# Two-layer transformer with three gated attention branches and a feed-forward network

A Trainium2 kernel in raw Bass, and a series of changes to it. Each change is traced through the code, then its result is given.

The kernel keeps the residual `h` in SBUF and runs `DEPTH` = 2 layers, each with three attention branches (`FOX`, `MLA`, `SWA`), their gates, an output projection and a feed-forward part. SP loads weight chunks of eight 128-column blocks into two `raw` buffers, and GpSimd splits each chunk into a high part `wh` and a low part `wl`. The PE takes blocks strictly in the order of `stream_plan` through `cur["b"]` (in its later loops through `pos["b"]`) and accumulates three products per block into the four PSUM tensors `ps`, while ScalarE and VectorE compute norms, softmax, gates and residuals. `schedule` builds one list of steps that the engines follow, and its `after` pairs name the counts that must be reached before a product may reuse a PSUM slot. Everything between engines, and dependent work on one engine, is ordered by `Signal` counts and plain semaphores.

## The inputs

The reference program's inputs, by name, type and shape:

~~~text
x: float32 [1, 512, 1024]
meta_tokens: float32 [16, 1024]
norm1_g: float32 [2, 1024]
w_in: float32 [2, 1024, 5800]
fox_forget_b: float32 [2, 8]
fox_q_g: float32 [2, 64]
fox_k_g: float32 [2, 64]
mla_q_a_g: float32 [2, 256]
mla_w_q_up: float32 [2, 256, 768]
mla_kv_a_g: float32 [2, 128]
mla_w_kv_up: float32 [2, 128, 1024]
mla_q_g: float32 [2, 96]
mla_k_g: float32 [2, 96]
swa_q_g: float32 [2, 64]
swa_k_g: float32 [2, 64]
swa_sinks: float32 [2, 8]
w_branch: float32 [2, 3, 512, 1024]
w_o: float32 [2, 1024, 1024]
norm2_g: float32 [2, 1024]
ffn_w_up: float32 [2, 1024, 5632]
ffn_conv_w: float32 [2, 3, 5632]
ffn_conv_b: float32 [2, 5632]
ffn_w_down: float32 [2, 2816, 1024]
~~~

## The kernel

This version passes the check below. Parts that the changes do not touch are left out, as marked.

~~~python
import concourse.bass as bass
import numpy as np
from concourse import mybir
F32 = mybir.dt.float32
F32R = mybir.dt.float32r
ALU = mybir.AluOpType
ACT = mybir.ActivationFunctionType
AX = mybir.AxisListType
P = 128
D = 1024
DEPTH = 2
SEQ = 512
META = 16
T = META + SEQ
TH = T // 2
KD = D // P
HEADS = 8
HD = 64
ROPE = 32
MQ = HD + ROPE
D_FF = 2816
FT = D_FF // P
EPS = 1e-6
NEG = -1.0e30
BRANCH_TILES = HEADS * HD // P
QTILES = 1 + SEQ // P
FOX, MLA, SWA = range(3)
BLK = 8
CW = BLK * P
RAW, SPLIT = 2, 4
OFF = np.cumsum([0, 512, 512, 512, 8, 256, 128, 32, 512, 128, 128])
O_FQ, O_FK, O_FV, O_FF, O_CQ, O_CKV, O_KR, O_SQ, O_SK, O_SV, O_GATE = (int(v) for v in OFF)
PC_N1, PC_N2 = 0, 8
PC_FQ, PC_FK, PC_QA, PC_KVA, PC_MQ, PC_MK, PC_SQ, PC_SK, PC_FB = 16, 17, 18, 20, 21, 22, 23, 24, 25
PC_SINK = 26
PC_CW = 34
PC_CB = PC_CW + 3 * 2 * FT
PC_ALL = PC_CB + 2 * FT
CC_ID, CC_ONE, CC_PAIR, CC_MASK, CC_CS, CC_ALL = 0, 128, 256, 384, 512, 512 + T
DW = META + 2 * P
DIST_AT = [0, META]
for _b in range(2, QTILES + 1):
    DIST_AT.append(DIST_AT[-1] + (META + P if _b == 2 else DW))
SQUARED = {"fq": P, "fk": P, "sq": P, "sk": P, "cq": P, "ckv": P, "mq": MQ, "mk": HD}
MEAN_OF = {"fq": HD, "fk": HD, "sq": HD, "sk": HD, "cq": 2 * P, "ckv": P, "mq": MQ, "mk": MQ}
FILL_SPAN = 0.7
SP_CQ = KD
SP_MERGED = SP_CQ + 3
SP_NORM2 = SP_MERGED + KD
SP_FFN = SP_NORM2 + KD
def stream_plan():
    b = []
    def tile(what, rows, m):
        b.extend((what, k, m) for k in range(rows))
    pad = [("pad", 0, 0)]
    b += [("ff", k, 0) for k in range(4)] + pad * 4 + [("ff", k, 0) for k in range(4, 8)] + pad * 4
    b += [("fv", k, m) for k in range(KD) for m in range(4)]
    for m in range(4):
        tile("fq", KD, m)
    for m in range(4):
        tile("fk", KD, m)
    for m in range(2):
        tile("cq", KD, m)
    tile("ckv", KD, 0)
    tile("kr", KD, 0)
    b += [("mv", 0, m) for m in range(4)]
    for h in range(HEADS):
        tile("mq", 2, h)
    for h in range(HEADS):
        tile("mk", 1, h)
    b += pad * 4
    gb = {}
    for br in (FOX, MLA, SWA):
        gb[br] = []
        for d in range(KD):
            gb[br] += [(f"g{br}", k, d) for k in range(KD)] + [(f"y{br}", k, d) for k in range(BRANCH_TILES)]
    n_mla = len(b)
    b += gb[FOX]
    b += [("sv", k, 0) for k in range(KD)]
    for m in range(4):
        tile("sq", KD, m)
    tile("sk", KD, 0)
    b += gb[MLA] + gb[SWA]
    for m in range(KD):
        tile("wo", KD, m)
    for f in range(FT):
        tile("up", KD, f)
        tile("up", KD, FT + f)
    for m in range(KD):
        tile("dn", FT, m)
        b += pad * 2
    assert len(b) % (BLK * 4) == 0
    return b
PLAN = stream_plan()
CHUNKS = len(PLAN) // BLK
def alibi_tables():
    i = np.arange(P)[:, None]
    out = []
    for b in range(1, QTILES):
# ... lines 100 to 106 left out
        if b == 1:
            band = band[:, P:]
        out.append(np.concatenate([meta, band], axis=1))
    m = np.arange(META)
    dm = np.zeros((P, META))
# ... lines 112 to 128 left out
class Signal:
    def __init__(self, nc, name, counts, before=0):
        self.sem = nc.alloc_semaphore(name)
        self.name, self.n = name, 0
        self.before = before
        self.per_layer = counts.get(name, 10 ** 5)
    def inc(self, ins, by=1):
        ins.then_inc(self.sem, by)
        self.n += by
        return self.n
    def skip(self, n):
        self.n += n
    def wait(self, eng, layer, n):
        eng.wait_ge(self.sem, layer * self.per_layer + (n + self.before))
# ... lines 143 to 161 left out
def schedule():
# ... lines 163 to 167 left out
    squares = {"n": 0, "mine": {}}
    def gemm(kind, m=0, stat=False):
        t = dict(kind=kind, m=m, g=tiles["n"], slot=None, stat=None)
        if stat:
            t["stat"] = stats["n"]
            stats["n"] += 1
        tiles["n"] += 1
        if kind in SQUARED:
            ring = "k" if kind == "mk" else "a"
            mine = squares["mine"].setdefault(ring, [])
            t["sqn"], t["par"] = squares["n"], len(mine) % 2
            squares["n"] += 1
            mine.append(t)
            t["prev"] = mine[-3] if len(mine) > 2 else None
        return t
    def attention(br, fillers):
        us = []
        for b in range(QTILES - 1, -1, -1):
            for h in range(HEADS):
                u = Unit(len(units), br, b, h)
                units.append(u)
                us.append(u)
        fill = list(fillers)
        pending = []
        weights = [0.0]
        for u in us:
            weights.append(weights[-1] + 0.5 + u.nk / 264)
        done = 0
        steps.append(("S", us[0]))
        for j, u in enumerate(us):
            if j + 1 < len(us):
                steps.append(("S", us[j + 1]))
            want = min(len(fill), int(len(fill) * weights[j + 1] / weights[-1] / FILL_SPAN + 1e-9))
            for p in range(len(u.parts)):
                u.part_ids.append(parts["n"])
                parts["n"] += 1
                steps.append(("T", u, p))
                if done < want:
                    steps.append(("gemm", gemm(*fill[done])))
                    done += 1
                steps.append(("PV", u, p))
            while done < want:
                steps.append(("gemm", gemm(*fill[done])))
                done += 1
            if u.h == HEADS - 1:
                steps.append(("O", u))
                pending.append(u)
                while pending and done == len(fill):
                    steps.append(("OT", pending.pop(0)))
        assert not pending
        steps.append(("end", br))
    def project(kinds):
        late = []
        for t in kinds:
            if t["kind"] == "mv":
                while late:
                    steps.append(("stat", late.pop(0)))
            steps.append(("gemm", t))
            if late:
                steps.append(("stat", late.pop(0)))
            if t["stat"] is not None:
                late.append(t)
        for t in late:
            steps.append(("stat", t))
    def gate_branch(br):
        out = []
        for d in range(KD):
            out += [("g", (br, d)), ("y", (br, d))]
        return out
    project([gemm("ff"), gemm("fv")] + [gemm("fq", m, True) for m in range(4)]
            + [gemm("fk", m, True) for m in range(4)])
    attention(FOX, [])
    a = [gemm("cq", 0), gemm("cq", 1, True), gemm("ckv", 0, True), gemm("kr")]
    a[1]["tiles"], a[2]["tiles"] = a[0:2], a[2:3]
    a += [gemm("mv")]
    a += [gemm("mq", h, True) for h in range(HEADS)] + [gemm("mk", h, True) for h in range(HEADS)]
    project(a)
    attention(MLA, gate_branch(FOX))
    project([gemm("sv")] + [gemm("sq", m, True) for m in range(4)] + [gemm("sk", 0, True)])
    attention(SWA, gate_branch(MLA))
    for t in gate_branch(SWA):
        steps.append(("gemm", gemm(*t)))
    steps.append(("merged", None))
    inside = False
    ring = 0
    for s in steps:
        if s[0] == "S":
            inside = True
        elif s[0] == "end":
            inside = False
            ring = 0
        elif s[0] == "gemm":
            t = s[1]
            if t["kind"] in ("fv", "mv", "sv"):
                t["slot"] = (0, 1, 2)
            elif inside:
                t["slot"] = (2,)
            else:
                t["slot"] = (ring % 3,)
                ring += 1
    last = {}
    for s in steps:
        if s[0] == "gemm":
            t = s[1]
            t["after"] = sorted({last[x] for x in t["slot"] if x in last})
            for x in t["slot"]:
                last[x] = t["g"]
    order = {"free": 0, "qkv": 0, "tmd": KD, "sgd": 0, "gmd": 0}
    freed = {}
    def frees(t, name, by=1):
        order[name] += by
        freed[t["g"]] = (name, order[name])
    for s in steps:
        if s[0] == "gemm":
            t = s[1]
            if t["kind"] in ("ff", "kr"):
                frees(t, "free")
            elif t["kind"] in ("fv", "mv", "sv"):
                frees(t, "qkv")
            elif t["kind"] == "g":
                frees(t, "sgd")
            elif t["kind"] == "y":
                frees(t, "gmd")
        elif s[0] == "stat":
            t = s[1]
            if t["kind"] == "mq":
                frees(t, "free")
                order["qkv"] += 1
            elif t["kind"] in ("cq", "ckv"):
                for x in t["tiles"]:
                    frees(x, "tmd")
            else:
                frees(t, "qkv")
    for s in steps:
        if s[0] == "gemm":
            latest = {}
            for name, count in (freed[g] for g in s[1]["after"]):
                latest[name] = max(count, latest.get(name, 0))
            s[1]["after"] = list(latest.items())
    n_free = order["free"]
    return steps, units, tiles["n"], stats["n"], n_free
def build(nc, W, H, PRM, CST, DIST, OUT, counts):
    steps, units, n_tiles, n_stats, n_free = schedule()
    at = [(nc.sbuf_base + 63) // 64 * 64]
    def sb(name, shape, dt=F32, offset=None):
        size = int(np.prod(shape[1:])) * 4
        if offset is None:
            offset = at[0]
            at[0] += (size + 31) // 32 * 32
        t = nc.alloc_sbuf_tensor_at(name, shape, dt, offset=offset)
        return t
    h = sb("h", [P, KD, T])
    xh = sb("xh", [P, KD, T], F32R)
    xl = sb("xl", [P, KD, T], F32R)
    raw = sb("raw", [P, RAW, CW])
    wh = [sb(f"wh{i}", [P, CW], F32R) for i in range(SPLIT)]
    wl = [sb(f"wl{i}", [P, CW], F32R) for i in range(SPLIT)]
    attn_at = at[0]
    qt = sb("qt", [P, HEADS, T])
    kt = sb("kt", [P, HEADS, T])
    v = sb("v", [P, QTILES, HEADS * HD])
    oth = sb("oth", [P, BRANCH_TILES, T], F32R)
    otl = sb("otl", [P, BRANCH_TILES, T], F32R)
# ... lines 331 to 381 left out
    ps = [nc.alloc_psum_tensor(f"ps{i}", [P, 1024], F32) for i in range(4)]
# ... lines 383 to 387 left out
    CENTRE = 512 - TH
    def full(slot):
        return ps[slot][:, CENTRE:CENTRE + T]
    def half(slot, j):
        return ps[slot][:, CENTRE + j * TH:CENTRE + (j + 1) * TH]
    def value_bank(tt):
        return ps[tt // 2][:, (tt % 2) * 512:(tt % 2) * 512 + 512]
    def S(name, before=0):
        s = Signal(nc, name, counts, before)
        signals.append(s)
        return s
    signals = []
    s_cst = nc.alloc_semaphore("constants_loaded")
    s_hin = nc.alloc_semaphore("input_loaded")
    s_prm = nc.alloc_semaphore("params_loaded")
    s_out = nc.alloc_semaphore("output_stored")
    s_raw = [nc.alloc_semaphore(f"chunk_loaded{i}") for i in range(RAW)]
    s_hi = nc.alloc_semaphore("chunk_high_part")
    s_w = nc.alloc_semaphore("chunk_split")
    s_start = nc.alloc_semaphore("chunk_started")
    s_ini = nc.alloc_semaphore("eps_set")
    s_dist = nc.alloc_semaphore("distances_loaded")
# ... lines 410 to 445 left out
    WO_TILES = KD
    UP_TILES = 2 * FT
# ... lines 448 to 473 left out
    for s in steps:
        if s[0] == "gemm" and s[1]["kind"] == "y":
            last_y[s[1]["m"][0]] = s[1]["g"]
    by_name = {"free": free, "qkv": qkv, "tmd": tmd, "sgd": sgd, "gmd": gmd}
    def tile_of(t, i):
        if isinstance(i, int):
            return t[:, i, :]
        return t[:, bass.ds(i, 1), :].rearrange("p a t -> p (a t)")
    block = nc.Block()
    with block as blk:
        @blk.sync
        def _(sp):
            def load(n, s):
                sp.dma_start(raw[:, s, :], W[n, :, :]).then_inc(s_raw[s], 16)
            for k in range(0, KD, 4):
                sp.dma_start(h[:, k:k + 4, :], H[:, k:k + 4, :]).then_inc(s_hin, 16)
            sp.dma_start(cst[:, :], CST[:, :]).then_inc(s_cst, 16)
            for s in range(RAW):
                load(s, s)
            with sp.Fori(RAW, DEPTH * CHUNKS - RAW + 1, RAW) as n:
                for s in range(RAW):
                    sp.wait_ge(s_w, n + (s + 1 - RAW))
                    load(n + s, s)
            for k in range(KD):
                hup.wait(sp, DEPTH - 1, WO_TILES + k + 1)
                sp.dma_start(OUT[:, k, :], h[:, k, META:T]).then_inc(s_out, 16)
            sp.wait_ge(s_out, 16 * KD)
        @blk.gpsimd
        def _(pool):
            def split(n, s):
                r = s % RAW
                nc.gpsimd.tensor_copy(wh[s][:, :], raw[:, r, :]).then_inc(s_hi, 1)
                pool.wait_ge(s_hi, n + 1)
                nc.gpsimd.tensor_tensor(wl[s][:, :], raw[:, r, :], wh[s][:, :].bitcast(F32),
                                        ALU.subtract).then_inc(s_w, 1)
            nc.gpsimd.memset(carrier[:, :], 0.0)
            for s in range(SPLIT):
                pool.wait_ge(s_raw[s % RAW], 16 * (s // RAW + 1))
                split(s, s)
            with pool.Fori(SPLIT, DEPTH * CHUNKS - SPLIT + 1, SPLIT) as n:
                for s in range(SPLIT):
                    pool.wait_ge(s_raw[s % RAW], n * (16 // RAW) + 16 * (s // RAW + 1))
                    pool.wait_ge(s_start, n + (s + 2 - SPLIT))
                    nc.gpsimd.tensor_tensor(carrier[:, 1:2], carrier[:, 0:1], carrier[:, 0:1], ALU.add)
                    split(n + s, s)
        @blk.scalar
        def _(act):
            def link(l, ins):
                ca.wait(act, l, ca.inc(ins))
            def split_high(l, count, out, in_):
                tmd.wait(act, l, count)
                thd.inc(nc.scalar.activation(out, in_, ACT.Copy))
            def rsqrt_guess(l, rows, n, stat):
                st.wait(act, l, stat + 1)
                if stat > 1:
                    rsd.wait(act, l, stat - 1)
                s_ = stat % 2
                link(l, nc.scalar.activation(y0[0:rows, s_, :], full(3)[0:rows, :], ACT.Ln,
                                             scale=1.0 / n, bias=gts[0:rows, 2:3]))
                nc.scalar.activation(ms[0:rows, s_, :], full(3)[0:rows, :], ACT.Identity,
                                     scale=1.0 / n, bias=gts[0:rows, 2:3])
                y0d.inc(nc.scalar.activation(y0[0:rows, s_, :], y0[0:rows, s_, :], ACT.Exp, scale=-0.5))
# ... lines 536 to 542 left out
            with act.Fori(0, DEPTH) as l:
                def norm_input(which):
                    rsqrt_guess(l, P, D, stat_norm[which])
                    for k in range(KD):
                        split_high(l, split_norm[which] + k + 1, xh[:, k, :], tmp[:, k % 2, :])
# ... lines 548 to 624 left out
                def square_residual(base, i, par):
                    hup.wait(act, l, i + (base + 1))
                    ssd.wait(act, l, i + (base - 1))
                    hsd.inc(nc.scalar.activation(hsq[:, par, :], tile_of(h, i), ACT.Square))
# ... lines 629 to 644 left out
                for s_, n_ in ((cvd, 4), (sid, 2), (thd, 2)):
                    s_.skip(n_ * (FT // 2 - 1))
                xld.wait(act, l, SP_FFN + FT)
                act.dma_start(prm[:, :], PRM[l + 1, :, :]).then_inc(s_prm, 16)
                with act.Fori(0, KD - 3, 4) as m:
# ... lines 650 to 654 left out
        def _(pe):
            pe.wait_ge(s_cst, 16)
            with pe.Fori(0, DEPTH) as l:
                cur = {"b": 0}
                def block_at(c, i, chunk_no):
                    if i == 0:
                        pe.wait_ge(s_w, chunk_no + 1)
                        cur["fresh"] = True
                    a = i * P
                    return wh[c][:, a:a + P], wl[c][:, a:a + P]
                def issued(ins):
                    if cur.get("fresh"):
                        ins.then_inc(s_start, 1)
                        cur["fresh"] = False
                def take():
                    b = cur["b"]
                    cur["b"] += 1
                    c = b // BLK
                    return block_at(c % SPLIT, b % BLK, l * CHUNKS + c)
                def take_padded():
                    if cur["b"] % BLK == BLK // 2:
                        cur["b"] += BLK // 2
                    return take()
                def rows_out(slot, blocks, xhi, xlo, nk):
                    ins = None
                    for k in range(nk):
                        a_hi, a_lo = blocks()
                        for j in range(2):
                            sl = slice(j * TH, (j + 1) * TH)
                            a = nc.tensor.matmul(half(slot, j), a_hi, xhi(k)[:, sl], start=(k == 0), stop=False)
                            issued(a)
                            nc.tensor.matmul(half(slot, j), a_hi, xlo(k)[:, sl], start=False, stop=False)
                        for j in range(2):
                            sl = slice(j * TH, (j + 1) * TH)
                            ins = nc.tensor.matmul(half(slot, j), a_lo, xhi(k)[:, sl], start=False, stop=(k == nk - 1))
                    return ins
                def tok(tt):
                    return slice(0, P) if tt == 0 else slice(META + (tt - 1) * P, META + tt * P)
                def tokens_out(xhi, xlo, nk, width):
                    ins = None
                    for k in range(nk):
                        nb_ = width // P
                        first = take()
                        b0 = cur["b"] - 1
                        for _ in range(nb_ - 1):
                            cur["b"] += 1
                        c = (b0 // BLK) % SPLIT
                        a = (b0 % BLK) * P
                        whi, wlo = wh[c][:, a:a + width], wl[c][:, a:a + width]
                        for tt in range(QTILES):
                            o = value_bank(tt)[:, 0:width]
                            i0 = nc.tensor.matmul(o, xhi(k)[:, tok(tt)], whi, start=(k == 0), stop=False)
                            issued(i0)
                            nc.tensor.matmul(o, xhi(k)[:, tok(tt)], wlo, start=False, stop=False)
                            ins = nc.tensor.matmul(o, xlo(k)[:, tok(tt)], whi, start=False, stop=(k == nk - 1))
                    return ins
                def xk(t):
                    return lambda k: t[:, k, :]
                def stat(rhs, lhs, rows, first=True, last=True):
                    for j in range(2):
                        ins = nc.tensor.matmul(half(3, j), lhs[0:rows, :], rhs[0:rows, j * TH:(j + 1) * TH],
                                               start=first, stop=last)
                    return ins
                def norm_stat(which):
                    ssd.wait(pe, l, KD * which)
                    st.inc(stat(ssum, ones, P))
                last_bank3 = {"v": None}
                def bank3_free():
                    if last_bank3["v"]:
                        last_bank3["v"][0].wait(pe, l, last_bank3["v"][1])
                norm_stat(0)
                def x_ready(base):
                    seen = set()
                    def get(t):
                        def f(k):
                            if k not in seen:
                                seen.add(k)
                                xld.wait(pe, l, base + k + 1)
                            return t[:, k, :]
                        return f
                    return get
                norm_x = x_ready(split_norm[0])
                for s in steps:
                    if s[0] == "gemm":
                        t = s[1]
                        kind = t["kind"]
                        for name, count in t["after"]:
                            by_name[name].wait(pe, l, count)
                        slot = t["slot"][0]
                        if kind == "ff":
                            mm.inc(rows_out(slot, take_padded, norm_x(xh), norm_x(xl), KD))
                            cur["b"] += BLK // 2
                        elif kind in ("fq", "fk", "cq", "ckv", "kr", "sq", "sk", "g"):
                            mm.inc(rows_out(slot, take, xk(xh), xk(xl), KD))
                        elif kind == "mq":
                            if t["m"] == 0:
                                xld.wait(pe, l, SP_CQ + 2)
                            mm.inc(rows_out(slot, take, xk(lath), xk(latl), 2))
                        elif kind == "mk":
                            if t["m"] == 0:
                                xld.wait(pe, l, SP_CQ + 3)
                            mm.inc(rows_out(slot, take, lambda k: lath[:, 2, :], lambda k: latl[:, 2, :], 1))
                            if t["m"] == HEADS - 1:
                                cur["b"] += 4
                        elif kind in ("fv", "sv"):
                            mm.inc(tokens_out(xk(xh), xk(xl), KD, 512 if kind == "fv" else P))
                        elif kind == "mv":
                            xld.wait(pe, l, SP_CQ + 3)
                            mm.inc(tokens_out(lambda k: lath[:, 2, :], lambda k: latl[:, 2, :], 1, 512))
                        elif kind == "y":
                            if t["m"][1] == 0:
                                old.wait(pe, l, QTILES * (t["m"][0] + 1))
                            mm.inc(rows_out(slot, take, xk(oth), xk(otl), BRANCH_TILES))
                    elif s[0] == "stat":
                        t = s[1]
                        kind = t["kind"]
                        i = t["stat"]
                        y0d.wait(pe, l, i)
                        sqd.wait(pe, l, t["sqn"] + 1)
                        if kind == "cq":
                            stat(sq[:, 1 - t["par"], :], ones, P, True, False)
                            st.inc(stat(sq[:, t["par"], :], ones, P, False, True))
                        elif kind == "mk":
                            st.inc(stat(ksq[:, t["par"], :], ones, MQ))
                        elif kind == "mq":
                            st.inc(stat(sq[:, t["par"], :], ones, MQ))
                        elif kind == "ckv":
                            st.inc(stat(sq[:, t["par"], :], ones, P))
                        else:
                            st.inc(stat(sq[:, t["par"], :], pair, P))
                    elif s[0] == "S":
                        u = s[1]
                        if u.h == 0 and u.b == QTILES - 1:
                            qkv.wait(pe, l, qkv_end[u.br])
                            if u.br == FOX:
                                f4.wait(pe, l, 32)
                        if u.i >= 2:
                            pd.wait(pe, l, u.i - 1)
                        rows = {FOX: HD + 2, MLA: P, SWA: HD}[u.br]
                        kh = u.h // 4 if u.br == SWA else u.h
                        for k0, kn, col in u.ranges:
                            ins = nc.tensor.matmul(ps[u.i % 2][0:u.nq, u.base + col:u.base + col + kn],
                                                   qt[0:rows, u.h, u.q0:u.q0 + P], kt[0:rows, kh, k0:k0 + kn],
                                                   start=True, stop=True)
                        sS.inc(ins)
                    elif s[0] == "T":
# ... lines 801 to 836 left out
                    elif s[0] == "end":
                        pd.wait(pe, l, max(u.i for u in units if u.br == s[1]) + 1)
                        old.wait(pe, l, QTILES * (s[1] + 1))
                c0 = cur["b"] // BLK
                assert cur["b"] % BLK == 0
                def loop_tile(n, c, first_chunk, slot, x_hi, x_lo, nk, start_chunk):
                    pos = {"b": 0}
                    def blocks():
                        b = pos["b"]
                        pos["b"] += 1
                        cc = c + b // BLK
                        return block_at(cc % SPLIT, b % BLK, n + (start_chunk + cc))
                    return rows_out(slot, blocks, x_hi, x_lo, nk)
                assert c0 % SPLIT == 0, c0
                xw = {"done": False}
                with pe.Fori(0, WO_TILES - 3, 4) as m:
                    nbase = pe.snap(l * CHUNKS + m)
                    for j in range(4):
                        if j == 0:
                            xld.wait(pe, l, SP_MERGED + KD)
                        hup.wait(pe, l, m + (j - 3))
                        mm.inc(loop_tile(nbase, j, 0, j, xk(xh), xk(xl), KD, c0))
# ... lines 859 to 861 left out
                with pe.Fori(0, FT - 1, 2) as f:
                    nbase = pe.snap(l * CHUNKS + f * 2)
                    xld.wait(pe, l, split_norm[1] + KD)
                    for j in range(4):
                        free.wait(pe, l, f * 2 + (n_free + j - 3))
# ... lines 867 to 869 left out
                with pe.Fori(0, KD - 3, 4) as m:
                    nbase = pe.snap(l * CHUNKS + m * 3)
                    xld.wait(pe, l, SP_FFN + FT)
                    for j in range(4):
                        hup.wait(pe, l, m + (WO_TILES + j - 3))
# ... lines 875 to 878 left out
        def _(dve):
            def link(l, ins):
                cd.wait(dve, l, cd.inc(ins))
# ... lines 882 to 884 left out
            for k in range(KD):
                dve.wait_ge(hsd.sem, k + 1)
                if k == 0:
                    nc.vector.tensor_copy(ssum[:, :], hsq[:, 0, :]).then_inc(ssd.sem, 1)
                else:
                    dve.wait_ge(ssd.sem, k)
                    nc.vector.tensor_tensor(ssum[:, :], ssum[:, :], hsq[:, k % 2, :], ALU.add).then_inc(ssd.sem, 1)
            dve.wait_ge(s_cst, 16)
            with dve.Fori(0, DEPTH) as l:
                rstd_used = []
                def newton(stat):
                    y0d.wait(dve, l, stat + 1)
                    s_ = stat % 2
                    link(l, nc.vector.scalar_tensor_tensor(out=na[:, :], in0=y0[:, s_, :], scalar=-0.5,
                                                           in1=y0[:, s_, :], op0=ALU.mult, op1=ALU.mult))
                    link(l, nc.vector.tensor_tensor(na[:, :], na[:, :], ms[:, s_, :], ALU.mult))
                    for used in rstd_used:
                        used.wait(dve, l, used.n)
                    rstd_used.clear()
                    rsd.wait(dve, l, rsd.inc(nc.vector.scalar_tensor_tensor(
                        out=rstd[:, :], in0=na[:, :], scalar=1.5, in1=y0[:, s_, :],
                        op0=ALU.add, op1=ALU.mult)))
                def low(out, hi, tile):
                    thd.wait(dve, l, xld.n + 1)
                    return xld.inc(nc.vector.tensor_tensor(out, tile, hi.bitcast(F32), ALU.subtract))
                def norm_input(which):
                    y0d.wait(dve, l, stat_norm[which] + 1)
                    nc.vector.memset(ssum[:, :], 0.0)
                    newton(stat_norm[which])
                    rstd_used.append(tmd)
                    assert tmd.n == split_norm[which]
                    pc = PC_N1 if which == 0 else PC_N2
                    def scale(k):
                        if k >= 2:
                            xld.wait(dve, l, split_norm[which] + k - 1)
                        tmd.inc(nc.vector.scalar_tensor_tensor(
                            out=tmp[:, k % 2, :], in0=h[:, k, :], scalar=prm[:, pc + k:pc + k + 1],
                            in1=rstd[:, :], op0=ALU.mult, op1=ALU.mult))
                    scale(0)
# ... lines 924 to 930 left out
                nc.vector.tensor_scalar(gts[:, 1:2], prm[:, PC_SQ:PC_SQ + 1], HD ** -0.5, None, ALU.mult)
                link(l, nc.vector.tensor_scalar(nsink[:, :], prm[:, PC_SINK:PC_SINK + HEADS], -1.0, None, ALU.mult))
                norm_input(0)
                for s in steps:
                    if s[0] == "stat":
                        t = s[1]
                        kind = t["kind"]
                        src = full(t["slot"][0])
                        newton(t["stat"])
                        rstd_used.append(tmd if kind in ("cq", "ckv") else qkv)
                        if kind in ("fq", "fk", "sq", "sk"):
                            dst = qt if kind in ("fq", "sq") else kt
                            g = {"fq": gts[:, 0:1], "sq": gts[:, 1:2], "fk": prm[:, PC_FK:PC_FK + 1],
                                 "sk": prm[:, PC_SK:PC_SK + 1]}[kind]
                            for e in range(2):
                                r = slice(e * HD, (e + 1) * HD)
                                ins = nc.vector.scalar_tensor_tensor(
                                    out=dst[0:HD, 2 * t["m"] + e, :], in0=src[r, :], scalar=g[r, :],
                                    in1=rstd[r, :], op0=ALU.mult, op1=ALU.mult)
                            qkv.inc(ins)
                        elif kind == "cq":
                            for k in range(2):
                                t_ = t["tiles"][k]
                                tmd.inc(nc.vector.scalar_tensor_tensor(
                                    out=tmp[:, k, :], in0=full(t_["slot"][0]),
                                    scalar=prm[:, PC_QA + k:PC_QA + k + 1], in1=rstd[:, :],
                                    op0=ALU.mult, op1=ALU.mult))
                            for k in range(2):
                                low(latl[:, k, :], lath[:, k, :], tmp[:, k, :])
                        elif kind == "ckv":
                            xld.wait(dve, l, xld.n)
                            tmd.inc(nc.vector.scalar_tensor_tensor(
                                out=tmp[:, 0, :], in0=src, scalar=prm[:, PC_KVA:PC_KVA + 1], in1=rstd[:, :],
                                op0=ALU.mult, op1=ALU.mult))
                            low(latl[:, 2, :], lath[:, 2, :], tmp[:, 0, :])
                        elif kind == "mq":
                            free.wait(dve, l, free.inc(nc.vector.tensor_tensor(tmp[:, t["m"] % 2, :], src, gq[:, :],
                                                                               ALU.mult)))
                            qkv.inc(nc.vector.tensor_tensor(qt[:, t["m"], :], tmp[:, t["m"] % 2, :], rstd[:, :],
                                                            ALU.mult))
                        elif kind == "mk":
                            nc.vector.tensor_tensor(kt[HD:P, t["m"], :], krr[HD:P, :], rstd[HD:P, :], ALU.mult)
                            qkv.inc(nc.vector.scalar_tensor_tensor(
                                out=kt[0:HD, t["m"], :], in0=src[0:HD, :], scalar=prm[0:HD, PC_MK:PC_MK + 1],
                                in1=rstd[0:HD, :], op0=ALU.mult, op1=ALU.mult))
                    elif s[0] == "gemm":
                        t = s[1]
                        kind = t["kind"]
                        src = full(t["slot"][0])
                        if kind == "ff":
                            mm.wait(dve, l, t["g"] + 1)
                            free.inc(nc.vector.tensor_scalar(fz[0:8, :], src[0:8, :], prm[0:8, PC_FB:PC_FB + 1], None,
                                                             ALU.add))
                            free.wait(dve, l, free.n)
                            f1.inc(nc.vector.tensor_scalar(fm[0:8, :], fz[0:8, :], 0.0, None, ALU.min))
# ... lines 986 to 988 left out
                            link(l, nc.vector.tensor_tensor_scan(ld[0:8, :], cs[0:8, :], fs[0:8, :], 0.0,
                                                                 ALU.mult, ALU.add))
                            link(l, nc.vector.tensor_scalar(nld[0:8, :], ld[0:8, :], -1.0, None, ALU.mult))
                            nc.vector.memset(qt[HD:HD + 2, :, :], 1.0)
                            f3.inc(nc.vector.memset(kt[HD:HD + 2, :, :], 1.0))
                        elif kind in ("fv", "mv", "sv"):
                            width = P if kind == "sv" else HEADS * HD
                            mm.wait(dve, l, t["g"] + 1)
                            for tt in range(QTILES):
                                rows = META if tt == 0 else P
                                ins = nc.vector.tensor_copy(v[0:rows, tt, 0:width], value_bank(tt)[0:rows, 0:width])
                            qkv.inc(ins)
                        elif kind == "kr":
                            mm.wait(dve, l, t["g"] + 1)
                            gk = tmp[:, 1, :]
                            xld.wait(dve, l, xld.n)
                            nc.vector.tensor_scalar(gq[:, :], cs, prm[:, PC_MQ:PC_MQ + 1], MQ ** -0.5,
                                                    ALU.mult, ALU.mult)
                            link(l, nc.vector.tensor_scalar(gk, cs, prm[:, PC_MK:PC_MK + 1], None, ALU.mult))
                            t1, t2 = na, rstd
                            krd.wait(dve, l, 2)
                            nc.vector.tensor_tensor(t1[HD:MQ, :], src[HD:MQ, :], gk[HD:MQ, :], ALU.mult)
                            link(l, nc.vector.tensor_tensor(t2[HD:MQ, :], src[MQ:P, :], gk[MQ:P, :], ALU.mult))
                            nc.vector.tensor_tensor(krr[HD:MQ, :], t1[HD:MQ, :], t2[HD:MQ, :], ALU.add)
                            free.wait(dve, l, free.inc(nc.vector.tensor_tensor(krr[MQ:P, :], t1[HD:MQ, :],
                                                                               t2[HD:MQ, :], ALU.add)))
                        elif kind == "y":
                            br, d = t["m"]
                            mm.wait(dve, l, t["g"] + 1)
                            sgd.wait(dve, l, gmd.n + 1)
                            gate = gsb[:, gmd.n % 2, :]
                            dst = merged[:, d, :] if br == FOX else tmp[:, d % 2, :]
                            gmd.inc(nc.vector.scalar_tensor_tensor(out=dst, in0=gate, scalar=1.0, in1=src,
                                                                   op0=ALU.add, op1=ALU.mult))
                            if br != FOX:
                                gmd.wait(dve, l, gmd.n)
                                ins = nc.vector.tensor_tensor(merged[:, d, :], merged[:, d, :], tmp[:, d % 2, :],
                                                              ALU.add)
                                if br == MLA:
                                    link(l, ins)
                                else:
                                    tmd.inc(ins)
                    elif s[0] == "end":
                        pvd.wait(dve, l, parts_end[s[1]])
# ... lines 1033 to 1035 left out
                    elif s[0] == "S":
# ... lines 1037 to 1042 left out
                        if u.br == SWA:
                            if u.b == QTILES - 1 and u.h == 0:
                                dve.wait_ge(s_dist, l * 16 + 16)
                            link(l, nc.vector.scalar_tensor_tensor(
                                out=sc, in0=dist[0:u.nq, DIST_AT[u.b]:DIST_AT[u.b + 1]], scalar=-(2.0 ** -(u.h + 1)), in1=sc, op0=ALU.mult, op1=ALU.add))
                            link(l, nc.vector.tensor_reduce(nraw[0:u.nq, gi % 2, u.h:u.h + 1], sc, AX.X, ALU.max,
                                                            negate=True))
# ... lines 1050 to 1085 left out
                def residual(base_g, base, i, slot, scale):
                    mm.wait(dve, l, i + (base_g + 1))
                    hup.inc(nc.vector.scalar_tensor_tensor(out=tile_of(h, i), in0=full(slot), scalar=scale,
                                                           in1=tile_of(h, i), op0=ALU.mult, op1=ALU.add))
                    hsd.wait(dve, l, i + (base + 1))
                    ssd.wait(dve, l, i + base)
                    ssd.inc(nc.vector.tensor_tensor(ssum[:, :], ssum[:, :], hsq[:, slot % 2, :], ALU.add))
# ... lines 1093 to 1100 left out
                with dve.Fori(0, FT - 1, 2) as f:
                    for j in range(2):
# ... lines 1103 to 1117 left out
                        tmd.inc(nc.vector.tensor_tensor(am[:, j, :], si[:, j, :], cv[:, j, :], ALU.mult))
                        tmd.wait(dve, l, f + (tm0 + j + 1))
                        thd.wait(dve, l, f + (x0 + j + 1))
                        xld.inc(nc.vector.tensor_tensor(tile_of(al, f + j), am[:, j, :],
# ... lines 1122 to 1130 left out
def pack_weights(inp):
# ... lines 1132 to 1171 left out
    W = np.zeros((DEPTH * CHUNKS, P, CW), np.float32)
# ... lines 1173 to 1179 left out
    def cols(x, n):
        return x.reshape(n, P).T
# ... lines 1182 to 1200 left out
def kernel(**inputs):
# ... lines 1202 to 1212 left out
    def program(counts):
        nc = bacc.Bacc("TRN2", target_bir_lowering=False, num_devices=1, dynamic_dma_scratch_size=2048)
        args = [nc.dram_tensor(n, a.shape, F32, kind="ExternalInput").ap() for n, a in arrays.items()]
        args.append(nc.dram_tensor("out", (P, KD, SEQ), F32, kind="ExternalOutput").ap())
        return nc, build(nc, *args, counts)
# ... lines 1218 to 1224 left out
~~~

## The check

Each version is built for the chip and then run in the instruction-level simulator with its race detector on. The run must end, and the outputs must be finite and agree with the reference within bounds. A version can fail by a data race (a PSUM bank conflict among them), a semaphore race, a deadlock, NaN or inf, wrong values, a read of memory that it has not written, or a refusal by the build. The simulator fills memory that was never written with NaN and refuses most reads of bytes that still belong to an earlier tile.

## Change 1, to the kernel above

~~~diff
--- before.py
+++ after.py
@@ -234,16 +234,15 @@
         for d in range(KD):
             out += [("g", (br, d)), ("y", (br, d))]
         return out
-    project([gemm("ff"), gemm("fv")] + [gemm("fq", m, True) for m in range(4)]
-            + [gemm("fk", m, True) for m in range(4)])
+    project([gemm("ff")] + [gemm("fq", m, True) for m in range(4)] + [gemm("fk", m, True) for m in range(4)]
+            + [gemm("fv")])
     attention(FOX, [])
     a = [gemm("cq", 0), gemm("cq", 1, True), gemm("ckv", 0, True), gemm("kr")]
     a[1]["tiles"], a[2]["tiles"] = a[0:2], a[2:3]
-    a += [gemm("mv")]
-    a += [gemm("mq", h, True) for h in range(HEADS)] + [gemm("mk", h, True) for h in range(HEADS)]
+    a += [gemm("mq", h, True) for h in range(HEADS)] + [gemm("mk", h, True) for h in range(HEADS)] + [gemm("mv")]
     project(a)
     attention(MLA, gate_branch(FOX))
-    project([gemm("sv")] + [gemm("sq", m, True) for m in range(4)] + [gemm("sk", 0, True)])
+    project([gemm("sq", m, True) for m in range(4)] + [gemm("sk", 0, True), gemm("sv")])
     attention(SWA, gate_branch(MLA))
     for t in gate_branch(SWA):
         steps.append(("gemm", gemm(*t)))
~~~

The change makes `schedule` issue the `fv`, `mv` and `sv` products last in their `project` calls, and leaves `stream_plan` as it was. Two things are to be checked: whether each product takes from the weight stream the blocks that `PLAN` holds for it, and whether every stat behind an `after` wait of `fv`, `mv` or `sv` is issued before that product on the PE.

`PLAN` streams `ff` in blocks 0–15, `fv` in 16–47, `fq` in 48–79 and `fk` in 80–111. The PE now takes `fq` right after `ff` and gets 16–47, `fv`'s weights; `fk` gets `fq`'s and `fv` would get `fk`'s. Those values are wrong, but that shows only if the run ends.

`project` issues each stat one product late, and its flush tests only for `mv`. The tail is therefore `fk` 3, stat of `fk` 2, `fv`, stat of `fk` 3. `fv` needs slots (0, 1, 2), last held by `fk` 1, 2 and 3. In `order["qkv"]` the stats of `fq` 0 to `fk` 2 are 1–7, `fv` itself is 8 and the stat of `fk` 3 is 9, so `after` asks for `qkv` 9.

The PE stops there with nine tiles done, `mm` at 9. VectorE has finished seven stats, `qkv` at 7, and reaches its `fv` step, where `mm.wait(dve, l, t["g"] + 1)` asks for 10. The tenth tile is `fv`. The stat that could raise `qkv` to 9 stands behind `fv` on both engines, so neither moves.

Verdict: it deadlocks.

Result: the version deadlocked.

~~~text
DeadlockException: Deadlock detected!
simulate(): machine quiescent with 12 timeline(s) still parked — deadlock:
  Core 0: DVE waits for PE, PE waits for DVE.
  The program has branches, so an instruction said to be still to come may never run.
  Core 0: DVE is stuck at I-9693 (TensorCopy, kernel.py:998): tile_ready (Sem111) is 9 and must be >= 10. PE I-2784 (Matmult, kernel.py:688) adds 1 on each pass of its loop, and PE is stuck in that loop at I-3267; 96 more instructions would add to it.
  Core 0: PE is stuck at I-3267 (RegisterAlu, just before kernel.py:705): qkv_written (Sem140) is 7 and must be >= 9. DVE I-9579 (TensorScalarPtr, kernel.py:946) adds 1 on each pass of its loop, and DVE is stuck in that loop at I-9693; 31 more instructions would add to it.
  Core 0: PL is stuck at I-19
~~~

## Change 2, to the kernel above

~~~diff
--- before.py
+++ after.py
@@ -898,9 +898,6 @@
                     link(l, nc.vector.scalar_tensor_tensor(out=na[:, :], in0=y0[:, s_, :], scalar=-0.5,
                                                            in1=y0[:, s_, :], op0=ALU.mult, op1=ALU.mult))
                     link(l, nc.vector.tensor_tensor(na[:, :], na[:, :], ms[:, s_, :], ALU.mult))
-                    for used in rstd_used:
-                        used.wait(dve, l, used.n)
-                    rstd_used.clear()
                     rsd.wait(dve, l, rsd.inc(nc.vector.scalar_tensor_tensor(
                         out=rstd[:, :], in0=na[:, :], scalar=1.5, in1=y0[:, s_, :],
                         op0=ALU.add, op1=ALU.mult)))
@@ -1010,6 +1007,7 @@
                             nc.vector.tensor_tensor(t1[HD:MQ, :], src[HD:MQ, :], gk[HD:MQ, :], ALU.mult)
                             link(l, nc.vector.tensor_tensor(t2[HD:MQ, :], src[MQ:P, :], gk[MQ:P, :], ALU.mult))
                             nc.vector.tensor_tensor(krr[HD:MQ, :], t1[HD:MQ, :], t2[HD:MQ, :], ALU.add)
+                            krd.wait(dve, l, 2)
                             free.wait(dve, l, free.inc(nc.vector.tensor_tensor(krr[MQ:P, :], t1[HD:MQ, :],
                                                                                t2[HD:MQ, :], ALU.add)))
                         elif kind == "y":
~~~

The change removes from `newton` the waits on the signals in `rstd_used`, and adds a second `krd.wait(dve, l, 2)` before the last `krr` write in `kr`. Two things are to be checked: whether all earlier readers of `rstd` are ordered before `newton` overwrites it, and whether the added `krd` wait can be met where it stands.

The removed waits named only `tmd` and `qkv`, which VectorE instructions increment. The printed readers of `rstd` are VectorE's too: `scale`, the stat branches, and `kr` through `t2`. In `newton` two instructions on `na` come after those readers, and `link` waits for each one's own `cd` increment before the write of `rstd` is issued.

The Trainium skill calls VectorE's queue a strict FIFO (page "PSUM — Partial Sum Buffer") and found one intervening VectorE instruction enough even against stale reads (page "VectorE: DVE Perf Modes"). Here two stand between, and both are waited for. When the second `link` passes, every earlier reader is done, so the removed waits added no order. The same two waits separate an `mq` head's last `tmp` read from the next write of that half.

The earlier `krd.wait(dve, l, 2)` still stands before the first `src` read. The added wait asks for the same count in the same layer, and `wait_ge` takes nothing from the semaphore. VectorE has already seen that count, so the second wait passes at once and holds nothing back.

Verdict: it passes the check.

Result: the version passed the check.

## Change 3, on top of change 2

~~~diff
--- before.py
+++ after.py
@@ -300,10 +300,7 @@
                 frees(t, "qkv")
     for s in steps:
         if s[0] == "gemm":
-            latest = {}
-            for name, count in (freed[g] for g in s[1]["after"]):
-                latest[name] = max(count, latest.get(name, 0))
-            s[1]["after"] = list(latest.items())
+            s[1]["after"] = [freed[g] for g in s[1]["after"]]
     n_free = order["free"]
     return steps, units, tiles["n"], stats["n"], n_free
 def build(nc, W, H, PRM, CST, DIST, OUT, counts):
@@ -1007,7 +1004,6 @@
                             nc.vector.tensor_tensor(t1[HD:MQ, :], src[HD:MQ, :], gk[HD:MQ, :], ALU.mult)
                             link(l, nc.vector.tensor_tensor(t2[HD:MQ, :], src[MQ:P, :], gk[MQ:P, :], ALU.mult))
                             nc.vector.tensor_tensor(krr[HD:MQ, :], t1[HD:MQ, :], t2[HD:MQ, :], ALU.add)
-                            krd.wait(dve, l, 2)
                             free.wait(dve, l, free.inc(nc.vector.tensor_tensor(krr[MQ:P, :], t1[HD:MQ, :],
                                                                                t2[HD:MQ, :], ALU.add)))
                         elif kind == "y":
~~~

The change stores every `after` pair as `freed` gives it, without keeping only the largest count per signal, and removes the later of the two `krd.wait(dve, l, 2)` calls in `kr`. Two things are to be checked: whether the earlier `krd` wait orders the `krr` writes and the `free` increment, and whether the PE's loop over unmerged pairs still waits for every slot's release.

In the version it starts from, `krd.wait(dve, l, 2)` stands twice in `kr`: after `t1, t2 = na, rstd` and after the first `krr` write. The first remains. It is in VectorE's stream ahead of both `src` reads and both `krr` writes, the second of which carries `free.inc`, so all four issue after count 2 is reached. The removed one asked for the same count of a semaphore that no wait lowers, so it ordered nothing more.

A product with one slot has at most one pair, and `fv` follows only `ff`, one pair. Merging mattered for two products. `mv` follows `cq` 1, `ckv` and `kr`: `tmd` 10, `tmd` 11, `free` 2. `sv` follows `mk` 6, `mk` 7 and FOX's last `y`: `qkv` 25, `qkv` 26, `gmd` 8.

The PE runs `by_name[name].wait(pe, l, count)` for every pair, so the largest count of each signal is still waited for. The smaller count is reached on the way to the larger, so the extra waits at 10 and 25 block nothing that 11 and 26 would let pass. Every slot is released before its reuse.

Verdict: it passes the check.

Result: the version passed the check.
